# A change to a kernel

A Trainium2 kernel in raw Bass. Each change is traced through the code before it is run; then its result is given, and at the end why.

## The inputs

From the reference program:

~~~python
D_MODEL = 1024
BATCH = 1
SEQ = 128
DEPTH = 2
DEC_BATCH = 1
DEC_SEQ = 512
PAST_LEN = 128
GRID_W = 64
N_ATT_LAYERS = (DEPTH + 1) // 2
N_SSD_LAYERS = DEPTH // 2
EPS = 1e-6
MIX_W = D_MODEL
DA_HEADS = 4
DA_HD = 64
DA_QK_W = DA_HEADS * 2 * DA_HD
DA_V_W = DA_HEADS * 2 * DA_HD
POOL_W = MIX_W - DA_V_W
POOL_WINDOWS = (2, 4, 8, 16)
POOL_GROUPS = 4
POOL_GC = POOL_W // POOL_GROUPS
ATT_IN_W = 2 * DA_QK_W + DA_V_W + POOL_W
Q_BLOCK = 128
ROPE_THETA = 10000.0
ROPE_NF = DA_HD // 4
SSD_DI = 2 * D_MODEL
SSD_HEADDIM = 64
SSD_HEADS = SSD_DI // SSD_HEADDIM
SSD_GROUPS = 4
SSD_STATE = 128
SSD_CONV = 3
SSD_CHUNK = 128
SSD_XBC_W = SSD_DI + 2 * SSD_GROUPS * SSD_STATE
SSD_IN_W = SSD_DI + SSD_XBC_W + 2 * SSD_HEADS
D_FF = 2816
FFN_CONV = 3
kernel_name = "hybrid_diffusion_diffattn_pool_ssd_step"
~~~

The reference program's inputs, by name, type and shape:

~~~text
x_prompt: float32 [1, 128, 1024]
x_sample: float32 [1, 512, 1024]
cache_k: float32 [1, 1, 128, 4, 2, 64]
cache_v: float32 [1, 1, 128, 4, 128]
state_ssm_fwd: float32 [1, 1, 32, 64, 128]
state_ssm_bwd: float32 [1, 1, 32, 64, 128]
c: float32 [1, 1024]
c_ctx: float32 [1024]
ada_w: float32 [2, 1024, 6144]
ada_b: float32 [2, 6144]
norm_mix_g: float32 [2, 1024]
norm_ffn_g: float32 [2, 1024]
att_w_in: float32 [1, 1024, 2048]
att_lambda: float32 [1, 4, 64]
att_subln_g: float32 [1, 128]
pool_w: float32 [1, 4, 128, 128]
pool_scale: float32 [1, 512]
att_w_out: float32 [1, 1024, 1024]
ssd_w_in: float32 [1, 1024, 5184]
ssd_conv_w: float32 [1, 3, 3072]
ssd_conv_b: float32 [1, 3072]
ssd_dt_bias: float32 [1, 2, 32]
ssd_a_log: float32 [1, 2, 32]
ssd_d: float32 [1, 32]
ssd_norm_g: float32 [1, 2048]
ssd_w_out: float32 [1, 2048, 1024]
ffn_w_up: float32 [2, 1024, 5632]
ffn_conv_w: float32 [2, 3, 5632]
ffn_conv_b: float32 [2, 5632]
ffn_w_down: float32 [2, 2816, 1024]
final_norm_g: float32 [1024]
~~~

## The kernel

This version passes the check below. Parts that the changes do not touch are left out, as marked.

~~~python
import math
from contextlib import ExitStack
import numpy as np
import concourse.bass as bass
from concourse import mybir
F32 = mybir.dt.float32
F32R = mybir.dt.float32r
ALU = mybir.AluOpType
ACT = mybir.ActivationFunctionType
AXX = mybir.AxisListType.X
P = 128
D = 1024
KD = D // P
# ... lines 14 to 17 left out
HALVES = (slice(0, HALF), slice(HALF, W))
S0 = NP_ + 2
PADS = slice(NP_, S0)
# ... lines 21 to 34 left out
FFN_TILES = 2 * FT + 3 * KD
T_E = T_F0 + FFN_TILES
T_O = T_E + 40
T_F1 = T_O + 16
T_END = T_F1 + FFN_TILES
A_B, A_E, A_O = T_B, T_E, T_O
# ... lines 41 to 58 left out
N_PAR_DMA = sum((PARAM_AT[n_] + r_ - 1) // P - PARAM_AT[n_] // P + 1 for n_, r_ in PARAM_ROWS)
N_PAR_DMA_0 = sum(PARAM_AT[n_] < P for n_, r_ in PARAM_ROWS)
def att_schedule():
    after = {}
    def put(t, q, *ev):
        after.setdefault((t, q), []).append(ev)
# ... lines 65 to 91 left out
    after[(15, 3)] = after.get((15, 3), []) + [("pwin", 3, 0), ("pout", 3), ("out", 0), ("out", 1)] + \
        after.pop((16, 0)) + [("o_high", 3), ("o_low", 3), ("out", 2), ("pool", 3), ("p_low", 3)]
    out = []
    for t in range(16):
        for q in range(4):
            out.append(("mm", t, q))
            out += after.get((t, q), [])
# ... lines 99 to 128 left out
def ssd_schedule():
    after = {}
    def put(e, q, *ev):
        after.setdefault((e, q), []).append(ev)
# ... lines 133 to 135 left out
    for g in range(GROUPS):
# ... lines 137 to 155 left out
        if g == GROUPS - 1:
            for i, ks in ((6, (0, 1, 2, 3)), (10, (4, 5, 6)), (13, (7, 8, 9)), (16, (10, 11))):
                for k in ks:
# ... lines 159 to 164 left out
    for e in range(40):
        for q in range(2):
            out.append(("mm", e, q))
            out += sorted(after.pop((e, q), []), key=lambda ev: ev[1])
    for k in sorted(after):
        out += after[k]
# ... lines 171 to 182 left out
CS_LIST = [ev for ev in SSD if ev[0] in ("csb", "csf")]
# ... lines 184 to 186 left out
        self.eng, self.sem, self.n, self.off = eng, sem, 0, 0
# ... lines 188 to 200 left out
def build(nc, A, O):
    with ExitStack() as ctx:
# ... lines 203 to 248 left out
        raw = [fixed(f"raw{i}", [P, KD, P]) for i in range(4)]
        w_hi = [fixed(f"w_hi{i}", [P, KD, P], F32R) for i in range(2)]
# ... lines 251 to 325 left out
        w_hi.append(at("w_hi_x", [P, KD, P], F32R, x_tok_at)[0])
        w_lo.append(at("w_lo_x", [P, KD, P], F32R, x_tok_at + w_size)[0])
        assert 2 * w_size <= CHUNKS * 512 * 4
        T_X = T_O + 2
# ... lines 330 to 355 left out
        N_MID, N_ALL = CHUNKS * (GROUPS - 1), CHUNKS * GROUPS
# ... lines 357 to 373 left out
        h2_d, _end = h2("h2_d", 2, early_at)
        assert _end <= early_end
        H2_HI = ((h2_a, 0, 3), (h2_b, 3, 7))
        H2_LO = ((h2_c, 0, 5), (h2_d, 5, 7))
        H2_PADS = ((h2_a, 0, h2_c, 0, 0, 3), (h2_b, 0, h2_c, 3, 3, 5), (h2_b, 2, h2_d, 0, 5, 7))
        def h_at_k(n, k):
            if n == 3 and k < 7:
                hi, lo = (next(t[:, k - a_, 0:W] for t, a_, b_ in of if a_ <= k < b_) for of in (H2_HI, H2_LO))
                return hi, lo
            return h_hi[:, k, :], h_lo[:, k, :]
        scr_x = nc.dram_tensor("scr_x", (P, KD, W), F32, kind="Internal").ap()
        scr_acs = nc.dram_tensor("scr_acs", (CHUNKS, 64, P), F32, kind="Internal").ap()
        ps = ctx.enter_context(nc.psum_tensor("ps", [P, 8 * 512], F32))
        def acc(slot):
            at0 = 1024 * slot + 512 - HALF
            return ps[:, at0:at0 + W]
        def so_slot(m):
            return m % 4
        def so_done(m):
            return T_O + (4 * (m // 2) + 2 * (m % 2) + 2 if m >= 2 else 3 + m)
        def acc_wide(slot):
            at0 = 1024 * slot + 512 - HALF - 1
            return ps[:, at0:at0 + W + 2]
        def att_acc(t, half):
            at0 = 512 * ((2 * t + half + 1) % 3)
            return ps[:, at0:at0 + HALVES[half].stop - HALVES[half].start]
        def x_bank(c):
            return 4 if c % 2 == 0 else 2
        def prob_sum(h, j, c):
            return 29 + 2 * (j % 2) if c else 5 * (h % 2) + j
        def fin_bank(c):
            return (4, 6, 0, 2, 4)[c]
        def bank(b, n=512, o=0):
            return ps[:, 512 * b + o:512 * b + o + n]
        def sem(name):
            return ctx.enter_context(nc.semaphore(name))
        raw_in = [sem(f"raw_in{i}") for i in range(4)]
        ada0_in = [sem(f"ada0_in{i}") for i in range(5)]
        x_back_hi = sem("x_back_hi")
        ada_att_in = [sem(f"ada_att_in{i}") for i in range(2)]
        ada1_in = [sem(f"ada1_in{i}") for i in range(4)]
        consts_in, par_dma, x_dma, bcast_in, wdt_in, ones_done = (sem(n) for n in
                                                       ("consts_in", "par_dma", "x_dma", "bcast_in", "wdt_in", "ones_done"))
        x_chunk = [sem(f"x_chunk{c}") for c in range(CHUNKS)]
        par_dma2, hs_hi_done, hs_ready = sem("par_dma2"), sem("hs_hi_done"), sem("hs_ready")
        x_spilled, x_back, rope_in, ck_dma, cv_dma0, cv_dma1 = (sem(n) for n in (
            "x_spilled", "x_back", "rope_in", "ck_dma", "cv_dma0", "cv_dma1"))
        inv_in = sem("inv_in")
        k_stored, v_stored, acs_stored, st_in_dma, st_stored, fg_in = (sem(n) for n in (
            "k_stored", "v_stored", "acs_stored", "st_in_dma", "st_stored", "fg_in"))
        R_in, R_used = [sem("R_in0"), sem("R_in1")], sem("R_used")
        RM_in = [sem("RM_in0"), sem("RM_in1")]
        RL_in = [sem("RL_in0"), sem("RL_in1")]
        w_hi_done, w_split, mm_done = sem("w_hi_done"), sem("w_split"), sem("mm_done")
        acc_free_dve, acc_free_act = sem("acc_free_dve"), sem("acc_free_act")
        dve_step = sem("dve_step")
        act_step = sem("act_step")
        par_ps = sem("par_ps")
        par_done = sem("par_done")
        svec_done = sem("svec_done")
        memset_done = sem("memset_done")
        xt_ps = sem("xt_ps")
        xt_done = sem("xt_done")
        wdt_hi_done = sem("wdt_hi_done")
        lam_e = sem("lam_e")
        lam_dma = sem("lam_dma")
        abc_done = sem("abc_done")
        lam_s = sem("lam_s")
        sv_moved = sem("sv_moved")
        ada_mm = sem("ada_mm")
        ada_rows = sem("ada_rows")
        ada_cols = sem("ada_cols")
        mod_done = sem("mod_done")
        sq_added = sem("sq_added")
        y_added = sem("y_added")
        sq_ready = sem("sq_ready")
        ss_done = sem("ss_done")
        ms_done = sem("ms_done")
        root_done = sem("root_done")
        diag_done = sem("diag_done")
# ... lines 454 to 459 stand in the diff
        ffn_v = sem("ffn_v")
        h_hi_done = sem("h_hi_done")
        h_ready = sem("h_ready")
        att_mm = sem("att_mm")
        half_done = sem("half_done")
        half_free = sem("half_free")
        att_free_act = sem("att_free_act")
        att_free_dve = sem("att_free_dve")
        q_roped = sem("q_roped")
        k_roped = sem("k_roped")
        smax = sem("smax")
        att_a = sem("att_a")
        o_sqd = sem("o_sqd")
        o_root = sem("o_root")
        o_dg = sem("o_dg")
        o_hi = sem("o_hi")
        pool_y = sem("pool_y")
        pool_hi = sem("pool_hi")
        g_ready = sem("mix_ready")
        ffn_id = sem("ffn_id")
        ffn_silu = sem("ffn_silu")
        hm_done = sem("hm_done")
        ffn_hi = sem("ffn_hi")
        f_ready = sem("ffn_ready")
        dtT_mm = sem("dtT_mm")
        dtT_copied = sem("dtT_copied")
        dt_xb = sem("dt_xb")
        dt_exp = sem("dt_exp")
        da_done = sem("da_done")
        acs_done = sem("acs_done")
        tot_w = sem("tot_w")
        acs_exp = sem("acs_exp")
        ssd_mm = sem("ssd_mm")
        ssd_free_act = sem("ssd_free_act")
        ssd_free_dve = sem("ssd_free_dve")
        conv_id = sem("conv_id")
        conv_silu = sem("conv_silu")
        xw_done = sem("xw_done")
        st_done = sem("st_done")
        seg_exp = sem("seg_exp")
        W_done = sem("W_done")
        y_done = sem("y_done")
        yn_hi = sem("yn_hi")
        y_ready = sem("y_ready")
        y_sqd = sem("y_sqd")
        y_ss = sem("y_ss")
        yr_ms = sem("yr_ms")
        yr_root = sem("yr_root")
        yr_dg = sem("yr_dg")
        yr_rb = sem("yr_rb")
        rbs_done = sem("rbs_done")
        fin_ps = sem("fin_ps")
        fin_y = sem("fin_y")
        so_x = sem("so_x")
        da_read = sem("da_read")
        pmat_in = sem("pmat_in")
        y_stored = [sem("y_stored0"), sem("y_stored1"), sem("y_stored2")]
        fin_root = sem("fin_root")
        block = ctx.enter_context(nc.Block())
        def pcol(name, i=0):
            return par[:, PARAM_AT[name] + i:PARAM_AT[name] + i + 1]
        def modc(layer, j, k, s):
            i = layer * 48 + j * 8 + k
            return mod[:, i, s:s + 1]
        def h_done(n, k):
            return h_ready, 8 * n + k + 1
        def rrow(n):
            return rbs if n else rrow_att
        def sums(n):
            return sums0[:, :] if n == 0 else sums_[:, :]
        def acc_free(a_):
            ends = acc_ends[a_]
            return (acc_free_act if ends[0] == "act" else acc_free_dve), ends[1]
        acc_ends, count = [], {"act": 0, "dve": 0}
        for a_ in range(A_F1 + FFN_TILES):
            who = "dve"
            if A_E <= a_ < A_O and (a_ - A_E) % 10 >= 6:
                who = "act"
            count[who] += 1
            acc_ends.append((who, count[who]))
        def dve_accs(a_):
            assert acc_ends[a_][0] == "dve"
            return acc_ends[a_][1]
# ... lines 543 to 579 left out
        def _(sp):
# ... lines 581 to 625 left out
            def load(slot, t, src, k=KD):
                if not (isinstance(t, int) and t < 4):
                    sp.wait_ge(w_split, t - 3)
                sp.dma_start(raw[slot][:, 0:k, :], src).then_inc(raw_in[slot], 16)
# ... lines 630 to 701 left out
            def ffn(l, t0):
                for p, (m0, n) in enumerate(PARTS):
                    first = 2 * m0 + 8 * p + t0
# ... lines 705 to 731 left out
            ffn(0, T_F0)
            def row_loads(n, d_):
                g, c = divmod(n, CHUNKS)
                if n == N_MID + 1:
                    sp.wait_ge(mm_done, T_E + 40)
                elif n >= 2:
                    sp.wait_ge(R_used, 2 * row_before(n) + 1 + d_)
                src = scr_acs[c, 32 * d_ + g * GH:32 * d_ + (g + 1) * GH, :]
                sp.dma_start(row_home(n)[:, d_, :, :], src.partition_broadcast(P)).then_inc(rows_in(n, d_)[0], 16)
            def state_loads(g):
                if g:
                    sp.wait_ge(ssd_mm, SSD_USE[("init", g - 1, 1)] + 1)
                for d_, name in enumerate(("state_ssm_fwd", "state_ssm_bwd")):
                    src = A[name][0, 0, g * GH:(g + 1) * GH].rearrange("(q r) p n -> (r p) q n", r=2)
                    sp.dma_start(st_in[:, d_, :, :], src).then_inc(st_in_dma, 16)
            def state_stores(g):
                for d_, name in enumerate(("new_state_fwd", "new_state_bwd")):
                    dst = O[name][0, 0, g * GH:(g + 1) * GH].rearrange("(q r) p n -> (r p) q n", r=2)
                    sp.wait_ge(*ssd_end(("stT", g, d_)))
                    sp.dma_start(dst, st_out[:, :, :]).then_inc(st_stored, 16)
            def beside(tile):
                for ev in SSD:
                    if SSD_TILE[ev] != tile:
                        continue
                    if ev[0] == "init" and ev[2] == 1 and ev[1] + 1 < GROUPS:
                        state_loads(ev[1] + 1)
                    if ev[0] == "yd":
                        n = CHUNKS * ev[1] + ev[2]
                        after = () if n == N_MID - 2 else (n + 1, n + 2) if n in (N_MID - 1, N_MID) else (n + 2,)
                        for i in after if n != N_MID - 1 else (n + 1,):
                            for d_ in range(2):
                                if i < N_ALL:
                                    row_loads(i, d_)
                    if ev[0] == "stT":
                        state_stores(ev[1])
            LEAD = 5
            for e in range(40):
                load(e % 4, T_E + e, w_ssd[:, :, ssd_col(e):ssd_col(e) + P])
                if e == 3:
                    sp.wait_ge(acc_free_dve, dve_accs(A_E - 1))
                    sp.dma_start(scr_x, xT[:, :, :]).then_inc(x_spilled, 16)
                if e == 4 + LEAD:
                    sp.wait_ge(*ssd_end(("acsT", 0, 1)))
                    sp.dma_start(scr_acs.rearrange("c h i -> h c i"),
                                 acsT.rearrange("p (c i) -> p c i", c=CHUNKS)).then_inc(acs_stored, 16)
                    sp.wait_ge(acs_stored, 16)
                    state_loads(0)
                    sp.wait_ge(da_read, 1)
                    for n in range(2):
                        for d_ in range(2):
                            row_loads(n, d_)
                beside(e - LEAD)
            for t in range(4):
                load(t, T_O + t, w_so[:, (t // 2) * 8:(t // 2) * 8 + 8, (t % 2) * P:(t % 2 + 1) * P])
                beside(40 + t - LEAD)
            for tile in range(40 + 4 - LEAD, max(SSD_TILE.values()) + 1):
                beside(tile)
            for j in range(4):
                if j == 2:
                    sp.wait_ge(*ssd_end(("yd", 3, 4)))
                    sp.wait_ge(st_stored, 128)
                    sp.wait_ge(mm_done, T_X + 1)
                    sp.dma_start(xT[:, :, :], scr_x).then_inc(x_back, 16)
                load(j, T_O + 4 + j, w_so[:, (j % 2) * 8:(j % 2) * 8 + 8, (2 + j // 2) * P:(3 + j // 2) * P])
            with sp.Fori(2, 4) as i:
                for j in range(4):
                    load(j, T_O + 4 * i + j, w_so[:, (j % 2) * 8:(j % 2) * 8 + 8, bass.ds((2 * i + j // 2) * P, P)])
            ffn(1, T_F1)
            sp.wait_ge(f_ready, 2 * FT)
            sp.dma_start(fg_bc[:, :], A["final_norm_g"].partition_broadcast(P)).then_inc(fg_in, 16)
            for c in range(CHUNKS):
                dst = O["y_prompt"][0] if c == 0 else O["y_sample"][0, (c - 1) * P:c * P, :]
                sp.wait_ge(fin_y, c + 1)
                sp.dma_start(dst, y_out[c % 3][:, :]).then_inc(y_stored[c % 3], 16)
            sp.wait_ge(y_stored[0], 32)
            sp.wait_ge(y_stored[1], 32)
            sp.wait_ge(y_stored[2], 16)
            sp.wait_ge(k_stored, 64)
            sp.wait_ge(v_stored, 64)
            sp.wait_ge(st_stored, 128)
# ... lines 812 to 818 stand in the diff
                    loads, before = (nc.snap(v, bass.OrderedEngineSet([pool.engine])) for v in (loads, before))
                pool.wait_ge(ones_done, 1)
                pool.wait_ge(raw_in[j], loads)
# ... lines 822 to 845 stand in the diff
                    pool.wait_ge(st_done, CS_AT[("csf", GROUPS - 2, 3)] + 1)
                    split(t % 4, t, t // 4, KD, slot=2, after=T_O)
                else:
                    split(t % 4, t, t // 4, KD, after=T_O + 1 if t == T_O + 4 else None)
            splits(T_O + 8, T_END - 8)
            splits(T_END - 8, T_END, last)
        @block.tensor
        def _(pe):
            mm, tr = nc.tensor.matmul, nc.tensor.transpose
            def steps(slot, aslot, x_of, ks, first=True, last=True, n=KD, ready=None, after=None, halves=HALVES):
                out = acc(aslot)
                for k in ks:
                    if ready is not None:
                        ready(k)
                    x_hi, x_lo = x_of(k)
                    for i, (w, x) in enumerate(((w_hi, x_hi), (w_hi, x_lo), (w_lo, x_hi))):
                        for cols in halves:
                            ins = mm(out[:, cols], w[slot][:, k, :], x[:, cols],
                                     start=first and k == 0 and i == 0, stop=last and k == n - 1 and i == 2)
                    if after is not None:
                        after(k)
                return ins
            def h_of(n):
                return lambda k: h_at_k(n, k)
            def g_of(k):
                return g_hi[:, k, :], g_lo[:, k, :]
            def y_of(part):
                return lambda k: (y_hi[:, 8 * part + k, :], y_lo[:, 8 * part + k, :])
            def begin(t, a_):
                pe.wait_ge(w_split, t + 1)
                if isinstance(a_, int):
                    if a_ >= 2:
                        pe.wait_ge(*acc_free(a_ - 2))
            def h_wait(n):
                def ready(k):
                    if k == 0 and n in (1, 3):
                        pe.wait_ge(shift_lo, min(n + 1, 3))
                    if (n, k) == (3, 7):
                        pe.wait_ge(shift_lo, 4)
                    pe.wait_ge(*h_done(n, k))
                return ready
            def ada_steps(steps, b=None):
                for s in steps:
                    raw_, sv = ada_bufs(s)
                    pe.wait_ge(*ada_landed(s))
                    if s == 0:
                        pe.wait_ge(svec_done, 2)
                    elif s % 4 == 0 and b is None:
                        pe.wait_ge(mod_done, s // 4)
                    if s == 16:
                        pe.wait_ge(sv_moved, 1)
                    for k in range(2):
                        for q in range(4):
                            ins = mm(bank(6 if b is None else b, 2 * P)[32 * q:32 * q + 32, :], sv[:, 2 * (s % 4) + k, :],
                                     raw_[:, k, 2 * P * q:2 * P * (q + 1)],
                                     start=k == 0 and (s % 4 == 0 if b is None else s % 2 == 0),
                                     stop=k == 1 and (s % 4 == 3 if b is None else s % 2 == 1))
                    if b is None:
                        ins.then_inc(ada_mm, 1)
                return ins
            def ada_turn(m, b=6):
                pe.wait_ge(ada_rows, m + 1)
                for j in range(2):
                    ins = tr(bank(b, P, j * P), ada_row_of(m)[:, j * P:(j + 1) * P], ident)
                return ins
            def burst(m):
                ada_steps(range(4 * m, 4 * m + 4))
            def ss(n):
                pe.wait_ge(sq_added, 7 * n)
                for c in range(CHUNKS):
                    ins = mm(bank(7, 1, c), sums(n)[:, chunk_col(c):chunk_col(c) + P], ones[:, 0:1], start=True,
                             stop=True)
                ins.then_inc(ss_done, 1)
            def rb(src, pair=4):
                mm(bank(pair, P), ones[:, :], src[:, 0, :], start=True, stop=True)
                return mm(bank(pair + 1), ones[:, :], src[:, 1:CHUNKS, :], start=True, stop=True)
            def norm_rb(n):
                pe.wait_ge(diag_done, n + 1)
                rb(diag).then_inc(rb_done, 1)
            pe.wait_ge(consts_in, 16)
# ... lines 926 to 955 left out
            def out_first(ks):
                for k in ks:
# ... lines 958 to 960 left out
                    for half, cols in enumerate(HALVES):
                        if (k, half) == (OUT_FIRST[0], 1):
                            pe.wait_ge(half_free, 16)
                        for i, (w, x) in enumerate(((w_hi, g_hi), (w_hi, g_lo), (w_lo, g_hi))):
# ... lines 965 to 967 left out
            for ev in ATT:
                kind = ev[0]
                if kind == "mm":
# ... lines 971 to 983 left out
                    for k in range(4 * (q % 2), 4 * (q % 2) + 4):
# ... lines 985 to 990 left out
                        for i, (w, x) in enumerate(((w_hi, x_hi), (w_hi, x_lo), (w_lo, x_hi))):
# ... lines 992 to 1002 left out
                if kind == "S":
# ... lines 1004 to 1009 left out
                    for half in range(2 if j else 1):
                        k0, n = (P + half * (KEYS // 2), KEYS // 2) if j else (0, P)
                        for c in range(2):
                            rows = slice(HD * c, HD * c + HD)
# ... lines 1014 to 1092 left out
            def ffn(l, t0, a0):
                n_ = 2 * l + 1
                for p, (m0, n) in enumerate(PARTS):
                    tp, ap = t0 + 2 * m0 + 8 * p, a0 + 2 * m0 + 8 * p
# ... lines 1097 to 1101 left out
                    def pair(i, peeled):
                        for half in range(2):
# ... lines 1104 to 1107 left out
                            def row(k, half=half):
                                if half == 0 and k == 5:
                                    ss(n_)
                                if half == 1 and k == l:
                                    norm_rb(n_)
                            steps(half, half, h_of(n_), range(KD), ready=h_wait(n_) if begins and half == 0 else None,
                                  after=row if begins else None).then_inc(mm_done, 1)
# ... lines 1115 to 1153 left out
            def y_part(k, tiles=(0, 1)):
                pe.wait_ge(y_ready, k + 1)
                part = k // KD
                for m in tiles:
                    t = T_O + 2 * part + m
# ... lines 1159 to 1171 left out
            for ev in SSD:
                kind = ev[0]
                if kind == "mm":
                    _, e, q = ev
                    t = T_E + e
# ... lines 1177 to 1254 left out
                elif kind == "cb":
                    pe.wait_ge(conv_silu, 6 * g + 2)
                    b = ssd_begin(ev)
                    cols = slice(chunk_col(ev[2]), chunk_col(ev[2]) + P)
# ... lines 1259 to 1281 left out
                elif kind == "yo":
# ... lines 1283 to 1285 left out
                    cols = slice(chunk_col(c), chunk_col(c) + P)
# ... lines 1287 to 1307 left out
            def so_tile(m):
                for part in range(2):
# ... lines 1310 to 1318 left out
                    steps(part, so_slot(m), y_of(part), range(KD), first=part == 0, last=part == 1,
                          after=y_sums_row if (m, part) == (2, 0) else None).then_inc(mm_done, 1)
# ... lines 1321 to 1337 left out
        def _(act):
# ... lines 1339 to 1356 left out
            A_(sv_in[:, :, 0:2], svec[:, :, :], ACT.Copy).then_inc(svec_done, 1)
# ... lines 1358 to 1362 left out
            SEGS = ((0, slice(0, NP_)), (1, slice(S0, S0 + NS)))
# ... lines 1364 to 1366 left out
            def high(n, k):
                act.wait_ge(gain_done, n + 1)
                hi, _ = h_at_k(n, k)
                for s_, cols in SEGS:
                    ins = A_(hi[:, cols], xT[:, k, cols], ACT.Copy, scale=gain1[:, n, k, s_:s_ + 1])
                ins.then_inc(h_hi_done, 1)
            def shift_high(n, after):
                act.wait_ge(mod_done, after)
                i = (n // 2) * 48 + 24 * (n % 2)
                A_(h_hi[:, :, PADS], mod[:, i:i + 8, :], ACT.Copy).then_inc(shift_hi, 1)
# ... lines 1377 to 1379 left out
            for (s_, cols), done in zip(SEGS[::-1], (hs_hi_done, h_hi_done)):
                for k in range(KD):
                    A_(h_hi[:, k, cols], xT[:, k, cols], ACT.Copy, scale=gain1[:, 0, k, s_:s_ + 1]).then_inc(done, 1)
            shift_high(0, 2)
            def late_constants():
                act.wait_ge(wdt_in, 16)
                A_(wdt_hi[:, :, :], wdt[:, :, :], ACT.Copy).then_inc(wdt_hi_done, 1)
# ... lines 1387 to 1394 left out
            for ev in ATT:
# ... lines 1396 to 1410 left out
                if kind == "trk":
# ... lines 1412 to 1415 left out
                    A_(kT[h % 2][:, NP_ + NS:], bank(b, P, P), ACT.Copy)
                    A_(k_out[:, :], bank(b, P), ACT.Copy).then_inc(att_free_act, 1)
                elif kind == "trv":
# ... lines 1419 to 1422 left out
                    A_(v_tok[h % 2][:, 0:CHUNKS, :], bank(b, CHUNKS * P, 3 * P), ACT.Copy).then_inc(att_free_act, 1)
# ... lines 1424 to 1436 left out
                elif kind == "T":
# ... lines 1438 to 1440 left out
                    A_(attT[j % 2][:, 0:n, :], bank(b, n * P, 3 * P), ACT.Copy).then_inc(att_free_act, 1)
                elif kind == "PV":
# ... lines 1443 to 1447 left out
                    A_(o_sb[:, col:col + P], bank(b, P), ACT.Copy).then_inc(att_free_act, 1)
# ... lines 1449 to 1457 left out
                elif kind == "o_high":
                    h = ev[1]
                    act.wait_ge(*att_end(("rbO", h)))
                    A_(g_hi[:, h, :], o_nrm[:, :], ACT.Copy).then_inc(o_hi, 1)
                elif kind == "pool":
# ... lines 1463 to 1465 left out
                    A_(g_hi[:, 4 + pool_group(g), :], bank(b, W, 512 - HALF), ACT.Copy,
                       scale=pcol("pool_scale", pool_group(g))).then_inc(pool_hi, 1)
            def square(n, m, free, buf, before=False):
# ... lines 1469 to 1471 left out
                if isinstance(m, int) and m == 0:
                    act.wait_ge(ss_done, n)
                    buf = sums(n)
                else:
                    act.wait_ge(sq_added, 7 * (n - 1) if isinstance(m, int) and m < 2 else m + (7 * n - 9))
                A_(buf, xT_at(m), ACT.Square).then_inc(sq_ready, 1)
                if isinstance(m, int) and m == 7 and n in (1, 3):
                    high(n, 7)
            def xT_at(m):
                return xT[:, m, :] if isinstance(m, int) else xT[:, bass.ds(m, 1), :]
            act.wait_ge(g_ready, 8)
            act.wait_ge(att_mm, ATT_USE[("ada", 3)] + 1)
            A_(sv_ffn[:, :, :], sv_in[:, :, :], ACT.Copy).then_inc(sv_moved, 1)
            for m in range(8):
                if m % 4 == 0:
                    act.wait_ge((x_back, x_back_hi)[m // 4], 16)
                if m:
                    high(1, m - 1)
                if m == 7:
                    shift_high(1, 5)
                square(1, m, (acc_free_dve, dve_accs(A_B + m)), sq[m % 2][:, :])
            root(1)
            def param_at(row):
                return par[:, bass.ds(row, 1)] if not isinstance(row, int) else par[:, row:row + 1]
            def ffn(l, t0, a0):
                wc = PARAM_AT["ffn_conv_w"] + l * 132
                n_ = 2 * l + 1
                for p, (m0, n) in enumerate(PARTS):
                    tp, ap = t0 + 2 * m0 + 8 * p, a0 + 2 * m0 + 8 * p
                    f0 = FT * l + m0
                    def pair(i):
                        for half, buf in enumerate((cg, cv)):
                            act.wait_ge(ffn_v, 2 * i + (2 * f0 + half + 1))
                            m = i + (m0 + FT * half)
                            if half == 0:
                                if isinstance(i, int) and f0 == 0:
                                    pass
                                else:
                                    act.wait_ge(ffn_silu, i + f0)
                            elif not (isinstance(i, int) and f0 == 0):
                                act.wait_ge(hm_done, i + f0)
                            for s_, cols in ((0, slice(0, S0)), (1, slice(S0, W))):
                                b_ = 24 + 2 * half + s_
                                ins = A_(buf[:, cols], acc(half)[:, cols], ACT.Identity, bias=small[:, b_:b_ + 1],
                                         scale=param_at(m + (wc + 44)))
                            ins.then_inc(ffn_id, 1)
                        act.wait_ge(acc_free_dve, 2 * i + dve_accs(ap))
                        A_(sg[:, :], cg[:, :], ACT.Silu).then_inc(ffn_silu, 1)
                        act.wait_ge(hm_done, i + (f0 + 1))
                        dst = g_hi[:, i, :] if isinstance(i, int) else g_hi[:, bass.ds(i, 1), :]
                        A_(dst, hm[:, :], ACT.Copy).then_inc(ffn_hi, 1)
                    pair(0)
                    with act.Fori(1, n) as i:
                        pair(i)
                    if p == 2 and l == 0:
                        ad = ap + 2 * n
                        def down(i):
                            for half in range(2):
                                square(n_ + 1, 2 * i + half, (acc_free_dve, 2 * i + (dve_accs(ad) + half)), sq[half][:, :])
                        down(0)
                        with act.Fori(1, 4) as i:
                            down(i)
            ffn(0, T_F0, T_F0)
            root(2)
            for k in range(KD):
                act.wait_ge(t_done, k + 1)
                for s_, cols in SEGS:
                    ins = A_(h_hi[:, k, cols], tn[k % 2][:, cols], ACT.Identity, bias=modc(1, 0, k, s_))
                ins.then_inc(h_hi_done, 1)
            act.wait_ge(dtT_mm, 1)
            A_(dt_T[:, :], bank(6, W, 512 - HALF)[0:64, :], ACT.Copy).then_inc(dtT_copied, 1)
            act.wait_ge(x_spilled, 32)
            def ssd_wait(key):
                act.wait_ge(ssd_mm, SSD_USE[key] + 1)
                return 4 + SSD_USE[key] % 4
            def conv_row(name, i):
                return par[:, PARAM_AT[name] + i:PARAM_AT[name] + i + 1]
            def y_high(k):
                if k == 0:
                    act.wait_ge(mm_done, T_E + 40)
                act.wait_ge(*ssd_end(("yd", k // 4, 4)))
                A_(y_hi[:, k, :], yg[:, k, :], ACT.Copy, scale=pcol("ssd_norm_g", k)).then_inc(yn_hi, 1)
# ... lines 1554 to 1559 stand in the diff
            for ev in SSD:
                kind = ev[0]
                if kind == "mm":
                    _, e, q = ev
                    if q == 0:
                        continue
                    what, m = ssd_tile(e)
                    g, i = divmod(e, 10)
                    act.wait_ge(mm_done, T_E + e + 1)
                    if what == "z":
# ... lines 1570 to 1575 stand in the diff
                    if i == 2 and g:
                        act.wait_ge(*ssd_end(("trx", g - 1, 3, 1)))
                    if i > 2:
                        act.wait_ge(*ssd_end(("trx", g, i - 3, 1)))
# ... lines 1580 to 1585 stand in the diff
                g = ev[1]
                if kind == "ynorm":
                    y_high(ev[2])
                elif kind == "dtT":
                    act.wait_ge(dt_xb, 1)
                    step(A_(dt_e, dt_x, ACT.Abs))
                    step.wait()
                    A_(dt_e, dt_e, ACT.Exp, scale=-1.0).then_inc(dt_exp, 1)
                elif kind == "acsT":
                    act.wait_ge(tot_w, 1)
                    A_(eacs[:, :, :], acs[:, :, :], ACT.Exp)
                    A_(dec[:, :, :], dec[:, :, :], ACT.Exp)
                    A_(wst[:, :, :], wst[:, :, :], ACT.Exp).then_inc(acs_exp, 1)
                    for i in range(2):
                        b = ssd_wait(ev + (i,))
                        A_(acsT[:, 512 * i:512 + 128 * i], bank(b, 512 - 384 * i)[0:64, :], ACT.Copy
                           ).then_inc(ssd_free_act, 1)
                elif kind in ("trB", "trx"):
                    for i in range(2):
                        b = ssd_wait(ev + (i,))
                        cs = slice(1, CHUNKS) if i == 0 else slice(0, 1)
                        dst = b_tok[g % 2][:, cs, :] if kind == "trB" else \
                            x_tok[g % 2][:, cs, ev[2] * P:(ev[2] + 1) * P]
                        if g >= 2 and i == 0 and (kind == "trB" or ev[2] == 0):
                            act.wait_ge(*ssd_end(("yd", g - 2, 4)))
                            act.wait_ge(st_done, CS_AT[("csf", g - 2, 3)] + 1)
                        A_(dst, bank(b, P * (4 if i == 0 else 1)).rearrange("p (c n) -> p c n", n=P), ACT.Copy
                           ).then_inc(ssd_free_act, 1)
                elif kind == "init":
                    d_ = ev[2]
                    b = ssd_wait(ev)
                    if g:
                        act.wait_ge(ssd_mm, SSD_USE[("yo", g - 1, 4, 1)] + 1)
                    A_(st_f[1][:, :] if d_ == 0 else st_b[:, 3, :], bank(b), ACT.Copy).then_inc(ssd_free_act, 1)
                elif kind == "seg":
                    n = 5 * g + ev[2]
                    c = ev[2]
                    for d_ in range(2):
                        act.wait_ge(*rows_in(n, d_))
                        R_ = row_home(n)
                        for r in range(GH):
                            i = 32 * d_ + GH * g + r
                            ins = A_(R_[:, d_, r, :], R_[:, d_, r, :], ACT.Relu, bias=acs[:, c, i:i + 1], scale=-1.0)
                        step(ins)
                        step.wait()
                        A_(R_[:, d_, :, :], R_[:, d_, :, :], ACT.Exp, scale=-1.0).then_inc(seg_exp, 1)
                elif kind == "stT":
                    for d_ in range(2):
                        b = ssd_wait(ev + (d_,))
                        if g or d_:
                            act.wait_ge(st_stored, 16 * (2 * g + d_))
                        A_(st_out[:, :, :], bank(b).rearrange("p (q n) -> p q n", q=4), ACT.Copy
                           ).then_inc(ssd_free_act, 1)
            for k in range(12, 16):
                y_high(k)
            act.wait_ge(yr_ms, 1)
            A_(small[:, 8:13], small[:, 0:5], ACT.Sqrt).then_inc(yr_root, 1)
            act.wait_ge(x_back, 32)
            act.wait_ge(mod_done, ADA_LAST + 1)
            for hi, i, _, _, k0, k1 in H2_PADS:
                ins = A_(hi[:, i:i + k1 - k0, PADS], mod[:, 72 + k0:72 + k1, :], ACT.Copy)
            ins.then_inc(shift_hi, 1)
            for m in range(KD):
                square(3, m, (so_x, m + 1), sq[m % 2][:, :], before=m < 7)
                if m == 7:
                    A_(h_hi[:, 7, PADS], mod[:, 79, :], ACT.Copy).then_inc(shift_hi, 1)
            root(3)
            ffn(1, T_F1, A_F1)
            for c in range(CHUNKS):
                act.wait_ge(fin_ps, c + 1)
                step(A_(x_sq[:, :], bank(fin_bank(c), D), ACT.Square, accum_out=small[:, 16 + c:17 + c]))
                step.wait()
                A_(small[:, 8 + c:9 + c], small[:, 16 + c:17 + c], ACT.Sqrt, bias=small[:, 63:64], scale=1.0 / D
                   ).then_inc(fin_root, 1)
        @block.vector
        def _(dve):
            tt, ts, stt, cp = nc.vector.tensor_tensor, nc.vector.tensor_scalar, nc.vector.scalar_tensor_tensor, \
                nc.vector.tensor_copy
            step = Steps(dve, dve_step)
            RANGES = ((0, slice(0, NP_)), (1, slice(S0, S0 + NS)))
# ... lines 1666 to 1688 left out
            def gain(n, after):
                ks = slice(0, KD)
                dve.wait_ge(mod_done, after)
# ... lines 1692 to 1694 left out
                stt(gain1[:, n, ks, :], mod[:, c0 + ks.start:c0 + ks.stop, :], 1.0,
                    bc(par[:, g0 + ks.start:g0 + ks.stop], 2, 2), ALU.add, ALU.mult).then_inc(gain_done, 1)
# ... lines 1697 to 1702 left out
            def add_square(n, m, buf):
                dve.wait_ge(sq_ready, m + (8 * n - 7))
                if not (isinstance(m, int) and m == 1):
# ... lines 1706 to 1730 left out
            def scale(slot, n):
                step(tt(acc(slot), acc(slot), rrow(n)[:, :], ALU.mult))
                step.wait()
            def side_pads(slot):
                step(cp(acc_wide(slot)[:, 0:W + 2:W + 1], acc(slot)[:, PADS]))
# ... lines 1736 to 1784 left out
            def pool_in(p_, half):
                t, buf = 12 + p_, pb_in[p_ % 3]
                src = att_acc(t, half)
                if half == 0:
                    if p_ == 1:
                        dve.wait_ge(*att_end(("trk", 3)))
                        dve.wait_ge(*att_end(("trv", 3)))
                        for buf_ in pb_in[1:]:
                            for a_, b_ in ((0, 8), (8 + NP_, 152), (152 + NS, 672)):
                                step(nc.vector.memset(buf_[:, a_:b_], 0.0))
# ... lines 1795 to 1967 left out
            def col(t_, m):
                return t_[:, m, :] if isinstance(m, int) else t_[:, bass.ds(m, 1), :]
            def residual(l, j, m, slot):
                for s_, cols in RANGES:
                    if isinstance(m, int):
# ... lines 1973 to 1976 left out
                    ins = stt(x_, acc(slot)[:, cols], gate, x_, ALU.mult, ALU.add)
# ... lines 1978 to 1996 left out
            def ffn(l, t0, a0):
                wc, bc_ = PARAM_AT["ffn_conv_w"] + l * 132, PARAM_AT["ffn_conv_b"] + l * 44
                n_ = 2 * l + 1
# ... lines 2000 to 2004 left out
                root_row(n_)
                for p, (m0, n) in enumerate(PARTS):
                    tp, ap = t0 + 2 * m0 + 8 * p, a0 + 2 * m0 + 8 * p
# ... lines 2008 to 2010 left out
                    def pcol_at(r):
                        return par[:, r:r + 1] if isinstance(r, int) else par[:, bass.ds(r, 1)]
                    def pair(i):
                        for half, buf in enumerate((cg, cv)):
                            m = i + (m0 + FT * half)
                            dve.wait_ge(mm_done, 2 * i + (tp + half + 1))
                            if isinstance(i, int) and (p, i, half) == (0, 0, 0):
                                row(n_)
                            scale(half, n_)
                            side_pads(half)
                            nw = nws[:, m:m + 1] if isinstance(m, int) else nws[:, bass.ds(m, 1)]
# ... lines 2022 to 2029 left out
                            if l == 0 and isinstance(i, int) and half == 0:
                                mod_evac(ADA_FFN[p][0])
                        dve.wait_ge(ffn_silu, i + (f0 + 1))
                        if not (isinstance(i, int) and f0 == 0):
# ... lines 2034 to 2047 left out
                    def down(i):
                        for half in range(2):
                            dve.wait_ge(mm_done, 2 * i + (td + half + 1))
                            residual(l, 5, 2 * i + half, half)
                            if l == 0 and isinstance(i, int) and half == 0:
# ... lines 2053 to 2057 left out
                            if l == 0 and p == 2 and not isinstance(i, int):
                                add_square(n_ + 1, 2 * i + (half - 1), sq[1 - half])
# ... lines 2060 to 2064 left out
                if l == 0:
                    add_square(n_ + 1, 7, sq[1])
# ... lines 2067 to 2145 left out
            for ev in SSD:
# ... lines 2147 to 2197 left out
                elif kind in ("csb", "csf"):
# ... lines 2199 to 2201 left out
                    if CS_LIST.index(ev) + 1 < len(CS_LIST):
                        after = CS_LIST[CS_LIST.index(ev) + 1]
                        if after[1] == g:
                            weigh(after)
# ... lines 2206 to 2360 left out
~~~

## The check

Each version is built for the chip and then run in the instruction-level simulator with its race detector on. The run must end, and the outputs must be finite and agree with the reference within bounds. A version can fail by a data race, a semaphore race, a deadlock, NaN or inf, wrong values, a read of memory that it has not written, or a refusal by the build. The simulator fills memory that was never written with NaN and refuses most reads of bytes that still belong to an earlier tile.

## Change 1, to the kernel above

~~~diff
--- before.py
+++ after.py
@@ -454,6 +454,7 @@
         rb_done = sem("rb_done")
         t_done = sem("t_done")
         gain_done = sem("gain_done")
+        w_rounded = sem("w_rounded")
         shift_hi = sem("shift_hi")
         shift_lo = sem("shift_lo")
         raw_ready = sem("raw_ready")
@@ -812,7 +813,7 @@
         @block.gpsimd
         def _(pool):
             nc.gpsimd.memset(ones[:, :], 1.0).then_inc(ones_done, 1)
-            def split(j, t, i, k, slot=None, after=None):
+            def split(j, t, i, k, slot=None, after=None, rounded=False, late=False):
                 slot = j % 2 if slot is None else slot
                 loads, before = 16 * (i + 1), t - 1 if after is None else after
                 if not isinstance(t, int):
@@ -822,24 +823,31 @@
                 if not (isinstance(t, int) and t < 2):
                     pool.wait_ge(mm_done, before)
                 cuts = ((0, k // 2), (k // 2, k))
-                for a_, b_ in cuts:
+                for a_, b_ in () if rounded else cuts:
                     nc.gpsimd.tensor_scalar(w_hi[slot][:, a_:b_, :], raw[j][:, a_:b_, :], 1.0, None, ALU.mult
                                             ).then_inc(w_hi_done, 1)
                 for n_, (a_, b_) in enumerate(cuts):
-                    pool.wait_ge(w_hi_done, 2 * t + (1 + n_))
+                    if rounded:
+                        pool.wait_ge(w_rounded, 2 * t + (1 + n_ - 2 * (T_E + 2)))
+                    else:
+                        skipped = 2 * (T_O - T_E - 2) if isinstance(t, int) and t >= T_O or late else 0
+                        pool.wait_ge(w_hi_done, 2 * t + (1 + n_ - skipped))
                     ins = nc.gpsimd.tensor_tensor(w_lo[slot][:, a_:b_, :], raw[j][:, a_:b_, :],
                                                   w_hi[slot][:, a_:b_, :].bitcast(F32), ALU.subtract)
                 ins.then_inc(w_split, 1)
-            def splits(t0, t1, k=KD):
+            def splits(t0, t1, k=KD, rounded=False):
+                late = t0 >= T_O
                 with pool.Fori(t0 // 4, t1 // 4) as i:
                     for j in range(4):
-                        split(j, 4 * i + j, i, k)
+                        split(j, 4 * i + j, i, k, rounded=rounded, late=late)
             last = PARTS[2][1]
             for j in range(4):
                 split(j, j, 0, KD)
             splits(4, T_E - 8)
             splits(T_E - 8, T_E, last)
-            splits(T_E, T_O)
+            for t in range(T_E, T_E + 4):
+                split(t % 4, t, t // 4, KD, rounded=t >= T_E + 2)
+            splits(T_E + 4, T_O, rounded=True)
             for t in range(T_O, T_O + 8):
                 if t == T_X:
                     pool.wait_ge(*ssd_end(("yd", GROUPS - 2, CHUNKS - 1)))
@@ -1554,6 +1562,12 @@
                 if k >= 3:
                     act.wait_ge(y_added, k - 2)
                 A_(y_squares(k), yg[:, k, :], ACT.Square).then_inc(y_sqd, 1)
+            def round_ahead(t):
+                if t >= T_O:
+                    return
+                act.wait_ge(raw_in[t % 4], 16 * (t // 4 + 1))
+                for ks in (slice(0, KD // 2), slice(KD // 2, KD)):
+                    A_(w_hi[t % 2][:, ks, :], raw[t % 4][:, ks, :], ACT.Copy).then_inc(w_rounded, 1)
             def conv_buf(e):
                 g, i = divmod(e, 10)
                 return bT[g % 2] if i == 0 else cT[g % 2] if i == 1 else cx
@@ -1570,6 +1584,7 @@
                         if e == 36:
                             act.wait_ge(ssd_mm, SSD_USE[("yd", GROUPS - 2, 3)] + 1)
                         A_(yg[:, m, :], acc(e % 2), ACT.Silu).then_inc(acc_free_act, 1)
+                        round_ahead(T_E + e + 2)
                         continue
                     if i < 2 and g >= 2:
                         act.wait_ge(*ssd_end(("yd", g - 2, 4)))
@@ -1580,6 +1595,7 @@
                     buf = conv_buf(e)
                     A_(buf[:, :], acc(e % 2), ACT.Identity, bias=conv_row("ssd_conv_b", m),
                        scale=conv_row("ssd_conv_w", 24 + m)).then_inc(conv_id, 1)
+                    round_ahead(T_E + e + 2)
                     act.wait_ge(acc_free_dve, dve_accs(A_E + e))
                     A_(buf[:, :], buf[:, :], ACT.Silu).then_inc(conv_silu, 1)
                     continue
~~~

### Trace

1. Hunks in order.
 - Hunk 1 adds semaphore `w_rounded`.
 - Hunk 2 gives Pool's `split` the flags `rounded` and `late`. Rounded tiles skip the two `w_hi` writes and wait on `w_rounded`. Later tiles wait on `w_hi_done` less `skipped`. `splits` passes both flags. The SSD range becomes four static splits (T_E..T_E+3, rounded from T_E+2) plus a rounded loop T_E+4..T_O.
 - Hunk 4 adds `round_ahead(t)` on ScalarE: wait `raw_in[t % 4]`, then two Copies from `raw[t % 4]` to `w_hi[t % 2]`, each incrementing `w_rounded`.
 - Hunks 5 and 6 call it with `T_E + e + 2` after the z Silu and after the conv Identity.

2. Counts on ScalarE. The mm branch runs once per e (`if q == 0: continue`), in rising e. `round_ahead` acts for e = 0..37, tiles T_E+2..T_E+39, since T_O = T_E+40 and `if t >= T_O: return` drops e = 38 and 39. That makes 38 tiles and 76 increments.

3. Counts on Pool. Rounded tile t waits `2 * t + (1 + n_ - 2 * (T_E + 2))`: t = T_E+2 needs 1 and 2, T_E+20 needs 37 and 38, T_E+39 needs 75 and 76. ScalarE's increments come from one engine, whose queue the Trainium skill's PSUM page calls strict FIFO, so value 2m+1 means the first half of the m-th rounded tile. The counts agree.

4. Does `w_hi_done` still line up after the gap? Tiles 0..T_E+1 give 2(T_E+2). Tile T_O then gives the next two, so its first wait should be 2·T_E+5. The code asks 2·T_O+1−2·38 = 2·T_E+80+1−76 = 2·T_E+5. Static tiles T_O..T_O+7 take `t >= T_O`, and both later loops have `late = t0 >= T_O` true. In the four earlier calls `skipped` is 0, because T_E+1 < T_O. `splits(T_E - 8, T_E, last)` still passes `last` as k. No wait is off by one tile.

5. Slots. The static splits use `t % 4` and `t // 4`, while SP loads `load(e % 4, T_E + e, ...)`. FFN_TILES is 44+24 = 68, a multiple of 4, and the old `splits(T_E, T_O)` already needed T_E divisible by 4. So raw slot and load count agree: e = 0 rounds T_E+2 from raw[2] into w_hi[0], and Pool subtracts slot `j % 2` = 0 from raw[2]. T_E+4 is also a multiple of 4, so the loop starts at the right i.

6. Can ScalarE overwrite `w_hi[t % 2]` while it is in use? The last user is tile t−2 = T_E+e. Before the call stands `act.wait_ge(mm_done, T_E + e + 1)`, which is the same value t−1 that Pool waits for. PE began that tile only after `pe.wait_ge(w_split, t + 1)`, and `w_split` follows Pool's read of `w_hi`. Thus Pool write, Pool read, PE read and ScalarE write form a chain. For e = 0 the former writer is Pool itself (tile T_E), covered by the same chain.

7. Can Pool read `w_hi` early, or write `w_lo` early? Each half's subtract is preceded by its own `w_rounded` wait, and `pool.wait_ge(mm_done, before)` remains for `w_lo`. Going back, tile T_O writes w_hi[0] on Pool after mm_done ≥ T_O−1, so tile T_O−2, ScalarE's last writer of that slot, is finished. T_O+1 and w_hi[1] are ordered likewise.

8. Can SP refill `raw[j]` while ScalarE still reads it? `load` waits `w_split, t - 3`, the split of tile t−4. That split's second half waited for ScalarE's second Copy. ScalarE's read of raw follows the full 16 of `raw_in`, with only one load in flight per slot. Ordered at both ends; no other increment can meet that wait.

9. Does the new ScalarE wait close a cycle? At e, ScalarE needs load e+2. SP gets there after `w_split` ≥ T_E+e−1 (tile e−2, rounded at e−4) and after `beside(e - 4)`. Those events wait for `ssd_mm`, `R_used` and `ssd_end` of events attached to tile e−4, which by the names precede mm e in the list that PE, ScalarE and DVE all walk. The definition of SSD_TILE is left out.

10. The tight spot is e = 8, needing load 10, which SP issues after the `e == 4 + LEAD` block: `ssd_end(("acsT", 0, 1))`, `acs_stored`, `da_read`. Were acsT placed after mm 8, ScalarE would stall for ever. Its placement is left out, but the block sits at 4+LEAD beside `beside(e - LEAD)`, pointing to tile 4; dt comes from `wdt`, not from these tiles. Conversely, acsT and seg 0 need SP past load 9, hence the split of tile 5, rounded at e = 3, before them. The printed lines show no cycle.

11. Late waits: row load N_MID+1 asks `mm_done, T_E + 40`. It hangs off yd of n = N_MID, and load 39 (needed at e = 37) only follows `beside(33)`; the former version also needed load 39 to finish the 40 tiles. `load(4)` follows the spill wait on `dve_accs(A_E - 1)`, work before the SSD phase.

12. Does round_ahead delay something PE needs in order to reach mm e? It comes after `acc_free_act` or `conv_id`, and waits only for a load. PE tile e+2 already depended on tile e's accumulator being freed. For conv tiles the Silu now comes after the rounding, but the rounding does not depend on `conv_silu` of tile e, which leaves that path open-ended but acyclic.

13. Legality and values. ScalarE reads and writes SBUF; [128, 4, 128] fp32 to F32R by Copy matches the passing write of `wdt_hi`/`h_hi` by the same call. Copy is in every table set. Should ScalarE round otherwise than Pool, `w_lo` is still raw minus the `w_hi` actually stored. The semaphore list is around 150 of the 256 on the core, of which some are reserved. The negative constants in Pool's wait expressions resemble `t - 1`, already used with a loop value.

14. Weighing: no fault found. The riskiest new access is ScalarE's write of `w_hi[t % 2]`, closed by `act.wait_ge(mm_done, T_E + e + 1)`. The residual doubt is a cycle at e = 8 through unprinted schedule lines. The forecast is a pass.

Verdict before the run: it passes the check (chance of passing: 88 in 100).

### Result

The version passed the check.

## Why change 1 passed

A near version failed with a semaphore race:

~~~text
SemaphoreRace: Activation (I-11351) increments semaphore 150:w_hi_done from 188 to 189 and is not ordered after Pool (I-1355)'s wait for it >= 187, which can be met by Pool (I-1352) (incremented it to 187) and also by this update: on hardware the wait may pass after either.
~~~

From that version to this one:

~~~diff
--- before.py
+++ after.py
@@ -455,4 +455,5 @@
         t_done = sem("t_done")
         gain_done = sem("gain_done")
+        w_rounded = sem("w_rounded")
         shift_hi = sem("shift_hi")
         shift_lo = sem("shift_lo")
@@ -813,5 +814,5 @@
         def _(pool):
             nc.gpsimd.memset(ones[:, :], 1.0).then_inc(ones_done, 1)
-            def split(j, t, i, k, slot=None, after=None, rounded=False):
+            def split(j, t, i, k, slot=None, after=None, rounded=False, late=False):
                 slot = j % 2 if slot is None else slot
                 loads, before = 16 * (i + 1), t - 1 if after is None else after
@@ -827,12 +828,17 @@
                                             ).then_inc(w_hi_done, 1)
                 for n_, (a_, b_) in enumerate(cuts):
-                    pool.wait_ge(w_hi_done, 2 * t + (1 + n_))
+                    if rounded:
+                        pool.wait_ge(w_rounded, 2 * t + (1 + n_ - 2 * (T_E + 2)))
+                    else:
+                        skipped = 2 * (T_O - T_E - 2) if isinstance(t, int) and t >= T_O or late else 0
+                        pool.wait_ge(w_hi_done, 2 * t + (1 + n_ - skipped))
                     ins = nc.gpsimd.tensor_tensor(w_lo[slot][:, a_:b_, :], raw[j][:, a_:b_, :],
                                                   w_hi[slot][:, a_:b_, :].bitcast(F32), ALU.subtract)
                 ins.then_inc(w_split, 1)
             def splits(t0, t1, k=KD, rounded=False):
+                late = t0 >= T_O
                 with pool.Fori(t0 // 4, t1 // 4) as i:
                     for j in range(4):
-                        split(j, 4 * i + j, i, k, rounded=rounded)
+                        split(j, 4 * i + j, i, k, rounded=rounded, late=late)
             last = PARTS[2][1]
             for j in range(4):
@@ -1562,5 +1568,5 @@
                 act.wait_ge(raw_in[t % 4], 16 * (t // 4 + 1))
                 for ks in (slice(0, KD // 2), slice(KD // 2, KD)):
-                    A_(w_hi[t % 2][:, ks, :], raw[t % 4][:, ks, :], ACT.Copy).then_inc(w_hi_done, 1)
+                    A_(w_hi[t % 2][:, ks, :], raw[t % 4][:, ks, :], ACT.Copy).then_inc(w_rounded, 1)
             def conv_buf(e):
                 g, i = divmod(e, 10)
~~~

The easiest place to break was the count that tells Pool that `w_hi` is rounded, because two engines now write that buffer. In the near version ScalarE's Copy also incremented `w_hi_done`. Pool's `2 * t + (1 + n_)` equals 187 for the first half of t = 93. Pool supplies 187 and 188 for that tile, and 189 is ScalarE's first increment, for tile T_E+2. So T_E = 92 and t = 93 is T_E+1.

At e = 0 ScalarE has waited for `mm_done, T_E + e + 1`, which is 93: tile T_E is done, not T_E+1. Its wait on `raw_in` adds nothing later, because the load of tile T_E+2 follows `w_split` only up to tile T_E−2. Nothing orders its increment after Pool's wait for 187, or after the increments which that wait counts. The rule behind the message: an increment that could also meet a wait must be ordered after that wait or after the increments which the wait counts. On a chip, an early ScalarE increment could stand in for Pool's own, and the subtraction could read an unfinished half (not run).

Here `.then_inc(w_rounded, 1)` leaves each semaphore with one incrementing engine. The waits are rebased to match. Tile T_E+2 asks `w_rounded` for 1 and 2. Tile T_O asks `w_hi_done` for 2·132+1−76 = 189, exactly Pool's next increment after 188.

The trace in hindsight. The forecast was right. Steps 3 and 4 decided it: one engine feeds `w_rounded` with 76 increments, and `w_hi_done` resumes at 2·T_E+5, which recounts to 189 with T_E = 92. Step 10 is false in one part: it says that acsT needs SP past load 9, but in the printed lines SP waits for acsT (`sp.wait_ge(*ssd_end(("acsT", 0, 1)))`), and only seg 0 waits for the rows that SP loads after it. Step 3 leans on strict FIFO of the queue for the order of the two Copies' increments. The trace never said that sharing `w_hi_done` was the danger that the new semaphore removes. It named the overwrite of `w_hi[t % 2]` as riskiest, and that closure holds. Steps 9 and 10 rested on the unprinted `SSD_TILE` and the placement of acsT. The pass settles the doubt about a cycle at e = 8 in the simulator.

To carry over. When part of a buffer's writes moves to another engine, give that engine its own semaphore unless, for every wait on the shared one, the increments that the wait does not count are ordered after that wait or after the increments which the wait counts. Then recount both semaphores, including the waits after the moved range.
